# A change to a kernel

A Trainium2 kernel in raw Bass. Each change is traced through the code before it is run; then its result is given, and at the end why.

## The inputs

From the reference program:

~~~python
D_MODEL = 1024
BATCH = 1
SEQ = 512
DEPTH = 2
GLA_HEADS = 4
GLA_DK = 64
GLA_DV = 128
GLA_RANK = 16
GLA_TAU = 16.0
GLA_CHUNK = 64
DIFF_HEADS = 4
DIFF_DH = 64
DIFF_DV = 2 * DIFF_DH
Q_BLOCK = 128
A_QK = GLA_HEADS * GLA_DK
A_V = GLA_HEADS * GLA_DV
B_QK = DIFF_HEADS * 2 * DIFF_DH
B_V = DIFF_HEADS * DIFF_DV
EVEN_IN = 2 * A_QK + 2 * A_V + GLA_RANK + 2 * B_QK + B_V
EVEN_MIX = A_V + B_V
DIL_PATTERNS = ((128, 1), (512, 4), (2048, 16))
DIL_GROUPS = 3
DIL_HEADS = 4
DIL_DH = 128
ODD_IN = DIL_GROUPS * 3 * DIL_HEADS * DIL_DH
ODD_MIX = DIL_HEADS * DIL_DH
D_FF = 2816
CONV_W = 3
EPS = 1e-6
N_EVEN = (DEPTH + 1) // 2
N_ODD = DEPTH // 2
GRID_W = 64
CTX_LEN = 256
HEAD_DIM = 64
ATTN_WIDTH = D_MODEL // 2
N_Q_HEADS = ATTN_WIDTH // HEAD_DIM
N_KV_HEADS = 2
Q_GROUP = N_Q_HEADS // N_KV_HEADS
KV_WIDTH = N_KV_HEADS * HEAD_DIM
ATTN_SCALE = HEAD_DIM ** -0.5
ROPE_THETA = 10000.0
POOL_WINDOWS = (2, 4, 8, 16)
POOL_WIDTH = D_MODEL - ATTN_WIDTH
CHUNK = 128
N_MOD = 9
def setup_inputs(seed=0):
    out = dict(first_inputs(seed))
    for name, value in second_inputs(seed + 1).items():
        if name != "x":
            out[name + "_2"] = value
    return out
def setup_inputs(seed=0):
    import zlib
    import numpy as np
    out = dict(_drawn_inputs(seed))
    spreads = {}
    factors = {'norm_ffn': 2.999,
     'ev_b_a': 2.961,
     'ev_gla_gain': 6.311,
     'ev_dq_gain': 4.566,
     'ev_dk_gain': 4.969,
     'ev_lq1': 6.184,
     'ev_lk1': 8.0,
     'ev_diff_gain': 4.793,
     'od_q_gain': 8.0,
     'od_k_gain': 8.0,
     'ffn_conv_b': 6.192,
     'ctx_2': 8.0,
     'c_ctx_2': 4.253,
     'b_mod_2': 5.589,
     'norm_g_2': 3.245,
     'qk_norm_g_2': 8.0,
     'pool_scale_2': 8.0,
     'v_norm_g_2': 21.575,
     'b_sp_2': 31.081,
     'ev_lq2': 8.0,
     'ev_lk2': 8.0}
    for name, (base, spread) in spreads.items():
        noise = np.random.default_rng([zlib.crc32(name.encode()), seed]).standard_normal(out[name].shape)
        drawn = base * np.exp(spread * noise) if base else spread * noise
        out[name] = __import__('jax').numpy.asarray(drawn.astype(out[name].dtype))
    for name, factor in factors.items():
        out[name] = (out[name] * factor).astype(out[name].dtype)
    return out
~~~

## The kernel

This version passes the check below. Parts that the changes do not touch are left out, as marked.

~~~python
from contextlib import ExitStack
import numpy as np
import concourse.bass as bass
from concourse import mybir
F32 = mybir.dt.float32
F32R = mybir.dt.float32r
U32 = mybir.dt.uint32
ALU = mybir.AluOpType
ACT = mybir.ActivationFunctionType
AX_X = mybir.AxisListType.X
P = 128
D = 1024
# ... lines 13 to 18 left out
SLAB = 2048
WPOOL = 512
HW = SLAB // 2
# ... lines 22 to 28 left out
SEVEN = ('ffn00', 'ffn01', 'ffn10', 'ffn11')
SEVEN_RUNS = [(6, 10), (10, 18), (18, FC)]
def slab_of_chunk(c):
    return c if c < 10 else c + 4 if c < 18 else c + 8
PLAN = {}
_n = 0
for _name, _k in [("even_in", 13), ("even_out", 4), ("conv0", 34), ("odd_in0", 9), ("odd_in1", 9), ("odd_out", 4),
                  ("conv1", 34), ("ctx_ffn", 34), ("ffn00", 34), ("a_in", 4), ("ctx_kv", 1), ("a_in2", 1),
                  ("a_out", 4), ("ffn01", 34), ("ffn10", 34), ("c_in", 8), ("c_out", 4), ("ffn11", 34)]:
    PLAN[_name] = (_n, _k)
    _n += _k
NSLAB = _n
NORM_ROUND = {"mix0": None, "cffn0": ("even", 0), "mix1": ("conv0", 2), "cffn1": ("odd", 0), "ctx0": None,
              "m00": ("conv1", 2), "ctx1": ("ctx_ffn", 2), "m01": ("ffn00", 2), "m02": ("a", 0), "m10": ("ffn01", 2),
              "m11": ("ffn10", 2), "m12": ("c", 0)}
NORM = {n: i for i, n in enumerate(NORM_ROUND)}
HALVED = {"cffn0": ("even_out", 0, "conv0"), "mix1": ("conv0", 30, "odd_in0"), "cffn1": ("odd_out", 0, "conv1"),
          "m01": ("ffn00", 30, "a_in"), "m02": ("a_out", 0, "ffn01"), "m10": ("ffn01", 30, "ffn10"),
          "m11": ("ffn10", 30, "c_in"), "m12": ("c_out", 0, "ffn11")}
EXTRA = {}
for _name, (_last, _i, _next) in HALVED.items():
    assert PLAN[_next][0] == PLAN[_last][0] + _i + 4
    for _j in range(2):
        EXTRA[PLAN[_next][0] + _j] = _j
SHORT = {PLAN["odd_out"][0] + _i: 4 * 256 for _i in range(4)}
for _name in ("conv0", "conv1", "ctx_ffn", "ffn00", "ffn01", "ffn10", "ffn11"):
    for _i in range(30, 34):
        SHORT[PLAN[_name][0] + _i] = 6 * 256
def columns_of(s):
    end = SHORT.get(s, SLAB)
    return (end // 2 if end <= SLAB // 2 else SLAB // 2), end
# ... lines 60 to 67 stand in the diff
    return row.rearrange("p (r n) -> p r n", r=4)[:, :, a // 4:(a + HS) // 4]
def by_class(norm, run):
    return run.rearrange("p (n r) -> p r n", r=4) if norm in IN_CLASSES else run
def class_blocks(norm, run):
    return run.rearrange("p (r n) -> p r n", r=4) if norm in IN_CLASSES else run
PAD_MID = 200
RSTD_SLOT = {n: 1 if n == "m00" else 0 for n in NORM}
TOKENS = {n: CTX if n in ("ctx0", "ctx1") else S for n in NORM}
SUMS = {n: [(c, 0, S) for c in range(4)] + [(c, a, a + HS) for a in (0, HS) for c in range(4, 8)] if n in HALVED
        else [(c, 0, TOKENS[n]) for c in range(8)] for n in NORM}
# ... lines 78 to 90 left out
for _name, _k in [("even", 1), ("conv0", 3), ("odd", 1), ("conv1", 3), ("ctx_ffn", 3), ("ffn00", 3), ("a", 1),
                  ("ffn01", 3), ("ffn10", 3), ("c", 1), ("ffn11", 3)]:
# ... lines 93 to 97 left out
SPLIT = {}
_n = 0
for _name, _k in [("mix0", 16), ("even", 8), ("cffn0", 16), ("conv0", FC), ("mix1", 16), ("odd", 4), ("cffn1", 16),
                  ("conv1", FC), ("ctx0", 8), ("ctx_ffn", FC), ("ffn00", FC), ("m01", 16),
                  ("a", 8), ("m02", 16), ("ffn01", FC), ("m10", 16), ("ffn10", FC), ("m11", 16), ("c", 8), ("m12", 16),
                  ("ffn11", FC)]:
    SPLIT[_name] = (_n, _k)
# ... lines 105 to 123 left out
SILU_CH = {n: FC * i for i, n in enumerate(["conv0", "conv1", "ctx_ffn", "ffn00", "ffn01", "ffn10", "ffn11"])}
CONV_CH = {"conv0": 0, "conv1": FC}
NBLOCK = 2 * N_MOD * DC
class Run:
    def __init__(self, name, r, first, end):
        self.name, self.r = name, r
        self.c0, self.n = first, end - first
        self.k0 = PLAN[name][0] + slab_of_chunk(first)
        self.e = self.k0 + self.n - 1
        self.base = 0
    def slabs(self):
        return range(self.k0, self.k0 + self.n)
    def chunk(self, k):
        return self.c0 + k - self.k0
    def at(self, per, k, i):
        return per * (self.base + k - self.k0) + i
    def hi(self, k, what):
        return self.at(3, k, {"A21": 1, "Z": 2, "XY": 3}[what])
    def lo(self, k, what):
        if k == self.k0:
            return 4 * self.base - self.r + {"A21": 1, "XY": 2, "W": 3}[what]
        return 4 * self.base - self.r + 4 * (k - self.k0) + {"A21": 0, "XY": 1, "Z": 2, "W": 3}[what]
# ... lines 146 to 151 left out
    def product(self, k, what):
        if what == "Q1" and k == self.k0:
# ... lines 154 to 158 left out
RUNS = []
_n = 0
for _name in SEVEN:
    for _a, _b in SEVEN_RUNS:
        RUNS.append(Run(_name, len(RUNS), _a, _b))
        RUNS[-1].base = _n
        assert RUNS[-1].k0 % 2 == 1
        _n += _b - _a
RUN_AT = {r.k0: r for r in RUNS}
W_X, W_A12, W_W, W_Y, W_A22, W_A21, W_Z = 0, 512, 1024, SLAB, SLAB + 512, SLAB + 1024, SLAB + 1536
R_A11, R_A12, R_A22, R_A21 = 0, 512, 1024, 1536
MOD = {"conv0": (0, 44, 66, (3, 3)), "conv1": (22, 90, 112, (2, 0)), "ffn00": (None, None, 120, (3, 3))}
GROUP_ENDS = {"conv0": (16, FC), "conv1": (16, FC), "ffn00": (10, 18)}
# ... lines 172 to 188 left out
assert sorted(MOD_ORDER) == list(range(NBLOCK))
def build(nc, w_rank, stream, mod_stream, c_rows, params, xT, ctxT, keep, k_even, k_odd, k_a, w_a2, pool_w, w_spT, b_sp, out):
    def ts(i, n):
        return bass.ts(i, n)
    with ExitStack() as es:
# ... lines 194 to 206 left out
        raw = sb("raw", [P, 2, SLAB])
        whi = sb("whi", [P, 2, SLAB], F32R)
        wlo = sb("wlo", [P, 2, SLAB], F32R)
        stg_r, sq_r = scope([("stg_r", [P, 2, S], F32R), ("sq_r", [P, 2, S], F32R)])
        stg = sb("stg", [P, 2, S])
# ... lines 212 to 283 left out
        whi_half = sem("whi_half")
        wlo_done = sem("wlo_done")
        wlo_pool_done = sem("wlo_pool_done")
# ... lines 287 to 289 left out
        hi_done = sem("hi_done")
        lo_done = sem("lo_done")
# ... lines 292 to 379 left out
        def slab_of(name, i=0):
            return PLAN[name][0] + i
# ... lines 382 to 387 left out
        def w_hi(s):
            return xhi[:, EXTRA[s]] if s in EXTRA else whi[:, s % 2]
        def w_lo(s):
            return xlo[:, EXTRA[s]] if s in EXTRA else wlo[:, s % 2]
# ... lines 392 to 404 left out
        def mid_of(c):
            i = c if c < 10 else c - 8 if c < 16 else c - 16
            return (mid_hi[:, 0, i], mid_lo[:, 0, i]) if i < 8 else (mx_hi[:, i - 8], mx_lo[:, i - 8])
# ... lines 408 to 423 left out
        def _(sp):
            sp.dma_start(raw[:, 0, 0:NRANK], w_rank).then_inc(raw_loaded[0], 16)
            sp.dma_start(raw[:, 1, 0:HW], stream[0][:, 0:HW]).then_inc(raw_first, 16)
            for c in range(DC):
                sp.dma_start(x[:, c, :], xT[c * P:(c + 1) * P, :]).then_inc(x_loaded[c], 16)
                if c == 0:
                    sp.dma_start(raw[:, 1, HW:], stream[0][:, HW:]).then_inc(raw_loaded[1], 16)
            def load(s, slot, at):
                sp.wait_ge(wlo_done, s - 1)
                sp.wait_ge(wlo_pool_done, s - 1)
                sp.dma_start(raw[:, slot, :], at).then_inc(raw_loaded[slot], 16)
# ... lines 435 to 441 left out
            first = slab_of("conv1", 8)
            loads(2, first)
            sp.wait_ge(stg_ready, SPLIT["conv1"][0] + 1)
            sp.dma_start(cx[:], ctxT.rearrange("(c p) t -> p c t", p=P)).then_inc(ctx_loaded, 16)
            loads(first, NSLAB)
            for c in range(DC):
                sp.wait_ge(x_written, written(("ffn11", 2), c))
# ... lines 449 to 451 left out
        def _(pe):
            mm = nc.tensor.matmul
            def slab_split(s):
                pe.wait_ge(whi_done, s + 1)
                pe.wait_ge(wlo_done, s + 1)
                pe.wait_ge(wlo_pool_done, s + 1)
# ... lines 458 to 471 left out
            def unit_ready(norm, u):
                pe.wait_ge(hi_done, SPLIT[norm][0] + u + 1)
                pe.wait_ge(lo_done, SPLIT[norm][0] + u + 1)
# ... lines 475 to 518 left out
            def slab_out(s, slot, a_hi, a_lo, K, T, js=(0, 1), split0=None, after={}, banks=None):
                slab_split(s)
                for kc in range(K):
                    if split0 is not None:
                        pe.wait_ge(hi_done, split0 + kc + 1)
                        pe.wait_ge(lo_done, split0 + kc + 1)
# ... lines 525 to 587 left out
            def slabs(s0, n, a_hi, a_lo, K, T, split0=None):
                peel = min(2, n) if split0 is not None else 0
                for i in range(peel):
                    slab_out(s0 + i, (s0 + i) % 2, a_hi, a_lo, K, T, split0=split0 if i == 0 else None)
                if (n - peel) // 2 > 1:
                    with pe.Fori(0, (n - peel) // 2) as i:
                        for j in range(2):
                            s = s0 + peel + j
                            slab_out(s + 2 * i, s % 2, a_hi, a_lo, K, T)
                    rest = s0 + peel + (n - peel) // 2 * 2
                else:
                    rest = s0 + peel
                for s in range(rest, s0 + n):
                    slab_out(s, s % 2, a_hi, a_lo, K, T)
# ... lines 602 to 626 left out
            def down_slab(s, chunks, split0=None, js=(0, 1)):
                slab_split(s)
                for kc, c in enumerate(chunks):
                    if split0 is not None:
                        pe.wait_ge(hi_done, split0 + c + 1)
                        pe.wait_ge(lo_done, split0 + c + 1)
# ... lines 633 to 682 left out
            def ffn_seven(name, middle=None):
                s, n0 = slab_of(name), SPLIT[name][0]
                runs = [r for r in RUNS if r.name == name]
                for i in range(0 if middle else 2, runs[0].c0):
                    slab_out(s + i, (s + i) % 2, h_hi, h_lo, DC, S)
                    if middle and i == 1:
                        stat(middle, 0)
                seven_products(runs[0])
                for i in range(4):
                    down_slab(runs[0].e + 1 + i, range(0, 8), split0=n0 if i == 0 else None)
                seven_products(runs[1])
                for i in range(4):
                    down_slab(runs[1].e + 1 + i, range(8, 16), split0=n0 if i == 0 else None)
                seven_products(runs[2])
            def head_stats(name, tiles, width, T=S):
                for i in tiles:
                    n = HN[name][0] + i
                    o = aux[n % 2][:, 0:T]
                    if n not in PARTS:
                        pe.wait_ge(hn["sq"], n + 1)
                        mm(o, mean_of[width], sq[:, n % 2, 0:T], start=True, stop=True).then_inc(hn["stat"], 1)
# ... lines 704 to 709 left out
                    mm(o, mean_r[width][:], sq_lo(n, T), start=False, stop=True).then_inc(hn["stat"], 1)
# ... lines 711 to 869 left out
            for ps in range(2):
# ... lines 871 to 889 left out
                def odd_mix(n):
                    hh, r = ODD_U[n % 8]
                    if r == 0 and n // 4 >= 2:
                        pe.wait_ge(stg_ready, SPLIT["odd"][0] + n // 4 - 1)
# ... lines 894 to 990 left out
            def a_mix(p):
                j, t = A_U[2 * p]
                if t == 0 and j >= 1:
                    pe.wait_ge(stg_ready, SPLIT["a"][0] + j)
# ... lines 995 to 1017 left out
            pe.wait_ge(stg_ready, SPLIT["a"][0] + 7)
# ... lines 1019 to 1047 left out
        def _(act):
# ... lines 1049 to 1054 left out
            def split_next(s, i2=0, halves=(0, 1)):
                if s + 2 < NSLAB:
# ... lines 1057 to 1059 left out
                    if 0 in halves:
                        A(whi[:, s % 2, 0:mid], raw[:, s % 2, 0:mid], ACT.Copy).then_inc(whi_half, 1)
                    if 1 in halves:
                        A(whi[:, s % 2, mid:end], raw[:, s % 2, mid:end], ACT.Copy).then_inc(whi_done, 1)
# ... lines 1064 to 1075 left out
            def split_extra(s):
                act.wait_ge(raw_loaded[s % 2], 16 * (s // 2 + 1))
                A(w_hi(s)[:, 0:HW], raw[:, s % 2, 0:HW], ACT.Copy).then_inc(whi_half, 1)
                A(w_hi(s)[:, HW:], raw[:, s % 2, HW:], ACT.Copy).then_inc(whi_done, 1)
# ... lines 1080 to 1093 left out
            def unit_hi(norm, u):
# ... lines 1095 to 1101 left out
                if shift is None:
                    A(dst, y, ACT.Copy).then_inc(hi_done, 1)
                else:
                    A(dst, y, ACT.Identity, bias=shift).then_inc(hi_done, 1)
# ... lines 1106 to 1138 left out
            def split_hi(n, dst, T=S):
                act.wait_ge(stg_ready, n + 1)
                A(dst, stg[:, n % 2, 0:T], ACT.Copy).then_inc(hi_done, 1)
# ... lines 1142 to 1182 left out
            def ffn(name, kind, T, layer, middle=None, early=None, each=None):
                s0, n0 = slab_of(name), SPLIT[name][0]
                def chunk(s, slot, c, i2, n, dst):
# ... lines 1186 to 1213 left out
                    A(dst, stg[:, b, 0:T], ACT.Copy).then_inc(hi_done, 1)
# ... lines 1215 to 1252 left out
            def run_first(run):
# ... lines 1254 to 1256 left out
                A(fhi[:, W_A21:W_A21 + 512], raw[:, k % 2, R_A21:R_A21 + 512], ACT.Copy).then_inc(str_hi, 1)
# ... lines 1258 to 1260 left out
                A(fhi[:, W_A22:W_A22 + 512], raw[:, k % 2, R_A22:R_A22 + 512], ACT.Copy).then_inc(str_first_hi, 1)
            def run_second(run):
# ... lines 1263 to 1265 left out
                A(fhi[:, W_A12:W_A12 + 512], raw[:, k % 2, R_A12:R_A12 + 512], ACT.Copy).then_inc(whi_half, 1)
                act.wait_ge(wlo_pool_done, k + 1)
# ... lines 1268 to 1270 left out
            def take_a(run, k):
                act.wait_ge(str_prod, run.product(k, "Q1"))
                if run.base or k > run.k0:
                    act.wait_ge(str_block, run.block(k - 1, "C21") if k > run.k0 else 3 * run.base)
# ... lines 1275 to 1282 left out
            def ffn_seven(name, middle=None, late=None):
                s0, n0 = slab_of(name), SPLIT[name][0]
                runs = [r for r in RUNS if r.name == name]
                def silu_table():
                    A(small[:, 63:64], par[:, PC["eps"]:PC["eps"] + 1], ACT.Silu)
                def mid_high(c):
                    act.wait_ge(stg_ready, n0 + c + 1)
                    A(mid_of(c)[0], stg[:, (n0 + c) % 2, :], ACT.Copy).then_inc(hi_done, 1)
# ... lines 1291 to 1303 left out
                def seven(run, k):
                    c = run.chunk(k)
                    n, last = n0 + c, k == run.e
                    if not last:
                        act.wait_ge(str_prod, run.product(k, "Q1"))
                        act.wait_ge(raw_loaded[(k + 1) % 2], 16 * ((k + 1) // 2 + 1))
                        A(fhi[:, W_A21:W_A21 + 512], raw[:, (k + 1) % 2, R_A21:R_A21 + 512], ACT.Copy).then_inc(str_hi, 1)
                    act.wait_ge(str_prod, run.product(k, "Q7"))
                    if run.base or k > run.k0:
                        act.wait_ge(str_block, run.block(k - 1, "C12") if k > run.k0 else 3 * run.base)
# ... lines 1314 to 1317 left out
                    if run.base or k > run.k0:
                        act.wait_ge(str_block, run.block(k - 1, "C11") if k > run.k0 else 3 * run.base)
                    A(copy_b, acc[k % 2][0][:, 0:HS], ACT.Copy).then_inc(str_copy, 1)
                    if not last:
# ... lines 1322 to 1324 left out
                        A(whi[:, :, W_X:W_X + 512], xy, ACT.Copy).then_inc(str_hi, 1)
                    else:
# ... lines 1327 to 1329 left out
                        A(whi[:, (k + 1) % 2, 0:mid], raw[:, (k + 1) % 2, 0:mid], ACT.Copy).then_inc(whi_half, 1)
                        A(whi[:, (k + 1) % 2, mid:end], raw[:, (k + 1) % 2, mid:end], ACT.Copy).then_inc(whi_done, 1)
# ... lines 1332 to 1334 left out
                    if not last:
                        take_a(run, k + 1)
                        act.wait_ge(str_prod, run.product(k, "Q4"))
                        A(whi[:, :, W_A12:W_A12 + 512], raw_a2(k + 1), ACT.Copy).then_inc(whi_half, 1)
                    act.wait_ge(slab_done, k + 1)
                    A(sg[:, n % 2, HS:], acc[k % 2][0][:, 0:HS], ACT.Silu).then_inc(silu_done, 1)
                    if not last:
                        act.wait_ge(wlo_pool_done, k + 2)
# ... lines 1343 to 1374 left out
            def attention(sems, n0, end, width, ncomp, p_ap, wt_ap, last_slab, after=None, only_first=False,
                          first=True):
# ... lines 1377 to 1413 left out
            A(whi[:, 0, 0:NRANK], raw[:, 0, 0:NRANK], ACT.Copy).then_inc(whi_done, 1)
            act.wait_ge(raw_first, 16)
            A(whi[:, 1, 0:HW], raw[:, 1, 0:HW], ACT.Copy).then_inc(whi_first, 1)
# ... lines 1417 to 1422 left out
            A(whi[:, 1, HW:], raw[:, 1, HW:], ACT.Copy).then_inc(whi_done, 1)
# ... lines 1424 to 1486 left out
            pair_out(slab_of("even_in", 11), bv[:, 0, :], bv[:, 2, :]).then_inc(evac_act, 1)
# ... lines 1488 to 1499 left out
            attention(sem_diff, 0, 16, lambda n: (DIFF_U[n][1] + 1) * P, 2, dtmp[0], dtmp[2], slab_of("even_in", 12), diff_after)
# ... lines 1501 to 1515 left out
            act.wait_ge(slab_done, slab_of("odd_in0"))
            act.dma_start(ko[:], k_odd).then_inc(stage_loaded, 16)
            for ps in range(2):
# ... lines 1519 to 1543 left out
                def odd_hi(j):
                    act.wait_ge(stg_ready, SPLIT["odd"][0] + j + 1)
                    A(h_hi[:, j, :], oo[:, j, :], ACT.Copy).then_inc(hi_done, 1)
# ... lines 1547 to 1549 left out
                attention(sem_odd, 8 * ps, 8 * ps + 8, lambda n: 768, 1, oP, oWT, slab_of(nm, 8), odd_units,
                          first=False)
# ... lines 1552 to 1581 left out
            last_round(slab_of("ctx_ffn", 30), "ctx1", each=m00_units)
            def load_rotation():
                act.dma_start(krot[:], k_a[:, 0:NROT]).then_inc(rot_loaded, 16)
            ffn_seven("ffn00", middle=ctx1_inverse, late=load_rotation)
            halved("m01")
            act.wait_ge(slab_done, slab_of("a_in"))
            act.dma_start(ka[:], k_a[:, NROT:]).then_inc(stage_loaded, 16)
            for i in range(2):
                take("a_in", i, qa[:, 2 * i, :])
                head_step("a", 2 * i, slab_of("a_in", i), [qa[:, 2 * i, :], qa[:, 2 * i + 1, :]])
# ... lines 1592 to 1595 left out
            take("a_in", 2, kall[:, CTX:])
            head_step("a", 4, slab_of("a_in", 2), [kall[:, CTX:]])
# ... lines 1598 to 1600 left out
            A(vall[:, 2:6, :].rearrange("p t n -> p (t n)"), acc[slab_of("a_in", 2) % 2][0][:], ACT.Copy)\
# ... lines 1602 to 1606 left out
            take("a_in", 3, pp[:, 0, 8:8 + S])
# ... lines 1608 to 1636 left out
            n0 = SPLIT["a"][0]
            a_exp(0)
            a_exp(1)
            act.wait_ge(slab_done, slab_of("a_in2") + 1)
            A(pp[:, 2, 8:8 + S], aux[2][:], ACT.Copy).then_inc(evac_act, 1)
            projections_taken(act, "a_in2")
# ... lines 1643 to 1656 left out
            split_next(slab_of("a_in2"))
            halved("m02", ACT.Silu)
            ffn_seven("ffn01")
            halved("m10", ACT.Silu)
            ffn_seven("ffn10")
            halved("m11", ACT.Gelu_apprx_tanh)
            def c_u(i):
                s = slab_of("c_in", i if i < 2 else i + 4)
# ... lines 1665 to 1672 left out
            for i in range(2):
                s = slab_of("c_in", 2 + 2 * i)
# ... lines 1675 to 1685 left out
            act.wait_ge(whi_done, slab_of("c_in", 5) + 3)
# ... lines 1687 to 1696 left out
            s = slab_of("c_in", 7)
            act.wait_ge(slab_done, s + 1)
            def c_hi(j):
                act.wait_ge(stg_ready, SPLIT["c"][0] + j + 1)
                A(h_hi[:, j, :], u[:, j, :], ACT.Copy).then_inc(hi_done, 1)
# ... lines 1702 to 1710 left out
            ffn_seven("ffn11")
            last_round(slab_of("ffn11", 30))
        @block.vector
        def _(dve):
            V = nc.vector
            step = [0]
            def link(ins):
                step[0] += 1
                ins.then_inc(dve_step, 1)
                dve.wait_ge(dve_step, step[0])
            def split_next(s, i2=0, halves=(0, 1)):
                if s + 2 < NSLAB:
                    mid, end = columns_of(s + 2)
                    if 0 in halves and pool_part(s) < mid:
# ... lines 1725 to 1731 stand in the diff
                    w = slice(mid, end)
                    V.tensor_tensor(wlo[:, s % 2, w], raw[:, s % 2, w], whi[:, s % 2, w].bitcast(F32),
                                    ALU.subtract).then_inc(wlo_done, 1)
            def stg_free(n):
                if n >= 2:
                    dve.wait_ge(hi_done, n - 1)
# ... lines 1738 to 1745 stand in the diff
            def add_square(norm, k):
                c, a, b = SUMS[norm][k]
                dve.wait_ge(sq_ready, SQ_AT[norm] + k + 1)
                if k >= 2:
                    dve.wait_ge(sum_done, SUM_AT[norm] + k - 1)
                V.tensor_tensor(ss[:, a:b], ss[:, a:b], sq[:, k % 2, a:b], ALU.add).then_inc(sum_done, 1)
            def unit_y(norm, u):
                c, a, b = UNITS[norm][u]
                n = SPLIT[norm][0]
# ... lines 1755 to 1757 left out
                if free > 0:
                    dve.wait_ge(hi_done, free)
                    dve.wait_ge(lo_done, free)
# ... lines 1761 to 1764 left out
            def unit_lo(norm, u):
                c, a, b = UNITS[norm][u]
                dve.wait_ge(hi_done, SPLIT[norm][0] + u + 1)
# ... lines 1768 to 1771 left out
                if shift is None:
                    V.tensor_tensor(dst, y, hi, ALU.subtract).then_inc(lo_done, 1)
                else:
                    V.scalar_tensor_tensor(out=dst, in0=y, scalar=shift, in1=hi, op0=ALU.add, op1=ALU.subtract)\
                        .then_inc(lo_done, 1)
# ... lines 1777 to 1801 left out
            def halved(norm, gate):
# ... lines 1803 to 1809 left out
                split_extra(s0 + 4)
# ... lines 1811 to 1814 left out
                split_extra(s0 + 5)
# ... lines 1816 to 1836 left out
            def residual(s, r, T, gate):
# ... lines 1838 to 1840 left out
                for j in range(2):
                    if j and s[0] + i == NSLAB - 1:
                        dve.wait_ge(slab_done, NSLAB + 1)
# ... lines 1844 to 1857 left out
            def w_low_two(at, src):
                w = slice(at, at + 512)
                return V.tensor_tensor(wlo[:, :, w], src, whi[:, :, w].bitcast(F32), ALU.subtract)
            def sum_xy(run, k):
                r = raw[:, k % 2]
# ... lines 1863 to 1865 left out
            def sum_z(run, k):
                dve.wait_ge(str_sum, run.sums(k, "XY"))
                V.tensor_tensor(zw[:, 0], xy[:, 0], raw[:, k % 2, R_A21:R_A21 + 512], ALU.add).then_inc(str_sum, 1)
            def sum_w(run, k):
                dve.wait_ge(str_sum, run.sums(k, "Z"))
                V.tensor_tensor(zw[:, 1], zw[:, 0], raw[:, k % 2, R_A22:R_A22 + 512], ALU.add).then_inc(wlo_pool_done, 1)
            def run_first(run):
                k = run.k0
# ... lines 1874 to 1878 left out
                w_low(W_A21, raw[:, k % 2, R_A21:R_A21 + 512]).then_inc(str_lo, 1)
                sum_z(run, k)
                dve.wait_ge(wlo_pool_done, k)
# ... lines 1882 to 1887 left out
                w_low(W_A22, raw[:, k % 2, R_A22:R_A22 + 512])
            def run_second(run):
                k = run.k0
                dve.wait_ge(str_hi, run.hi(k, "XY"))
                w_low(W_X, xy[:, 0]).then_inc(str_lo, 1)
                dve.wait_ge(whi_half, k - 1)
                w_low(W_A12, raw[:, k % 2, R_A12:R_A12 + 512]).then_inc(wlo_done, 1)
# ... lines 1895 to 1903 left out
            def ffn_seven(name, gate, early=None, middle=None):
                s0, n0 = slab_of(name), SPLIT[name][0]
                runs = [r for r in RUNS if r.name == name]
# ... lines 1907 to 1938 left out
                        dve.wait_ge(t_hi_done, 4 * SEVEN.index(name) + j + 1)
                        V.tensor_tensor(t_lo[:, i, :], t_sum[i], t_hi[:, i, :].bitcast(F32), ALU.subtract)\
                            .then_inc(t_lo_done, 1)
                def free(n):
                    dve.wait_ge(hi_done, n - 1)
                    dve.wait_ge(lo_done, n - 1)
                def normal(c):
                    s, n = s0 + slab_of_chunk(c), n0 + c
                    dve.wait_ge(silu_done, SILU_CH[name] + c + 1)
# ... lines 1948 to 1953 stand in the diff
                        t_second()
                    if c == 3:
                        t_low()
                def mid_low(c):
                    dve.wait_ge(hi_done, n0 + c + 1)
                    dve.wait_ge(lo_done, n0 + c)
                    V.tensor_tensor(mid_of(c)[1], stg[:, (n0 + c) % 2, :], mid_of(c)[0].bitcast(F32), ALU.subtract)\
                        .then_inc(lo_done, 1)
                def seven(run, k):
# ... lines 1963 to 1966 left out
                    if not last:
                        sum_xy(run, k + 1)
                        dve.wait_ge(str_hi, run.hi(k + 1, "A21"))
                        w_low(W_A21, raw[:, (k + 1) % 2, R_A21:R_A21 + 512]).then_inc(str_lo, 1)
                        sum_z(run, k + 1)
                    if k > run.k0:
                        mid_low(c - 1)
                    dve.wait_ge(str_prod, run.product(k, "Q2"))
                    dve.wait_ge(str_copy, run.copy(k, "A"))
                    if run.base + k - run.k0:
                        dve.wait_ge(str_silu, run.base + k - run.k0)
# ... lines 1978 to 1992 left out
                    dve.wait_ge(str_silu, run.base + k - run.k0 + 1)
                    dve.wait_ge(str_block, run.block(k, "C11"))
                    free(n)
                    V.tensor_tensor(stg[:, n % 2, 0:HS], sg[:, n % 2, 0:HS], c11, ALU.mult)
                    if not last:
                        dve.wait_ge(whi_half, k)
                        w_low_two(W_A12, raw_a2(k + 1)).then_inc(wlo_done, 1)
                    dve.wait_ge(silu_done, SILU_CH[name] + c + 1)
                    V.tensor_tensor(stg[:, n % 2, HS:], sg[:, n % 2, HS:], c12, ALU.mult).then_inc(stg_ready, 1)
# ... lines 2002 to 2004 left out
                    else:
                        next_split(k)
                        mid_low(c)
                for c in range(runs[0].c0):
# ... lines 2009 to 2011 left out
                for r, run in enumerate(runs):
                    for k in run.slabs():
# ... lines 2014 to 2033 left out
            def mod_bias(name):
                up_at, extra_at, down_at, rounds = MOD[name]
                dve.wait_ge(mod_col, MOD_END[name])
                runs = [(down_at, 4 * sum(rounds), 1)]
                if up_at is not None:
                    runs += [(up_at, FC, 2), (extra_at, FC, 1)]
                for m0, n, ws in runs:
# ... lines 2041 to 2056 left out
            def ffn(name, kind, T, layer, gate, middle=None, early=None, each=None):
                s0, n0 = slab_of(name), SPLIT[name][0]
                def chunk(s, slot, c, i2, n):
                    b = n % 2
                    g, v = acc[slot][0], acc[slot][1]
                    if kind == "conv":
                        wc = PC["conv_w"] + layer * 3 * 2 * FC
                        k0 = CONV_CH[name] + c
                        for h, (buf, ps) in enumerate(((cg, g), (cv, v))):
                            dve.wait_ge(center_done, 2 * k0 + h + 1 + 2 * i2)
                            for tap, sh in ((1, 1), (0, 2)):
                                if sh == 2:
                                    dve.wait_ge(tap_done, 4 * k0 + 2 * h + 1 + 4 * i2)
# ... lines 2070 to 2074 left out
                        dve.wait_ge(tap_done, 4 * k0 + 4 + 4 * i2)
# ... lines 2076 to 2086 left out
                    dve.wait_ge(hi_done, n - 1 + i2)
                    dve.wait_ge(lo_done, n - 1 + i2)
                    V.tensor_tensor(stg[:, b, 0:T], sg[:, b, 0:T], right, ALU.mult).then_inc(stg_ready, 1)
# ... lines 2090 to 2358 left out
            pair_out(slab_of("even_in", 11), bv[:, 1, :], bv[:, 3, :]).then_inc(evac_dve, 1)
# ... lines 2360 to 2367 left out
            def diff_lo(j):
                dve.wait_ge(hi_done, n0 + 5 + j)
                V.tensor_tensor(h_lo[:, 4 + j, :], stg[:, (n0 + j) % 2, :], h_hi[:, 4 + j, :].bitcast(F32),
                                ALU.subtract).then_inc(lo_done, 1)
            for j in range(4):
# ... lines 2373 to 2376 left out
                V.tensor_copy(stg[:, (n0 + 4 + j) % 2, :], bq[:, j, :]).then_inc(stg_ready, 1)
# ... lines 2378 to 2383 left out
            for ps in range(2):
# ... lines 2385 to 2387 left out
                def odd_out(i):
# ... lines 2389 to 2418 left out
                def odd_lo(j):
                    dve.wait_ge(hi_done, SPLIT["odd"][0] + j + 1)
                    V.tensor_tensor(h_lo[:, j, :], oo[:, j, :], h_hi[:, j, :].bitcast(F32), ALU.subtract)\
                        .then_inc(lo_done, 1)
# ... lines 2423 to 2471 left out
            def a_out(i):
# ... lines 2473 to 2489 left out
            take("a_in", 0, qa[:, 1, :])
            square_lo("a", 0)
            square_lo("a", 1)
            take("a_in", 1, qa[:, 3, :])
# ... lines 2494 to 2497 left out
            a_out(0)
            a_out(1)
            dve.wait_ge(ctx_normed, 8)
            for c in range(8):
# ... lines 2502 to 2504 left out
                if c == 3:
# ... lines 2506 to 2508 left out
                    take("a_in", 2, v_rows[:, CTX:])
                    square_lo("a", 4)
            for i in range(2):
                a_out(2 + i)
# ... lines 2513 to 2516 left out
            take("a_in", 3, pp[:, 1, 8:8 + S])
            a_out(4)
# ... lines 2519 to 2527 left out
            n0 = SPLIT["a"][0]
            def a_take(j):
# ... lines 2530 to 2532 left out
                V.tensor_copy(stg[:, (n0 + k) % 2, :], aux[3][:]).then_inc(stg_ready, 1)
            def pool_out(g):
# ... lines 2535 to 2537 left out
                V.tensor_scalar(stg[:, (n0 + 3 + g) % 2, :], acc[g // 2][g % 2][:], par[:, pc:pc + 1], None, ALU.mult)\
# ... lines 2539 to 2559 left out
            take("a_in2", 0, pp[:, 3, 8:8 + S])
            projections_taken(dve, "a_in2")
# ... lines 2562 to 2573 left out
            split_next(slab_of("a_in2"))
            halved("m02", 2)
            ffn_seven("ffn01", 3,
                early=lambda: adapt([(5, 1, 0, 0), (6, 1, 1, 0)], [(4, 1, 0, 0), (5, 1, 1, 0)]))
            halved("m10", 3)
            ffn_seven("ffn10", 4, early=lambda: adapt([(7, 1, 2, 0)], [(6, 1, 2, 0)]))
            halved("m11", 4)
            for i in range(7):
                s = slab_of("c_in", i)
# ... lines 2583 to 2590 left out
            n0 = SPLIT["c"][0]
# ... lines 2592 to 2602 left out
            def c_lo(j):
                dve.wait_ge(hi_done, n0 + j + 1)
                V.tensor_tensor(h_lo[:, j, :], u[:, j, :], h_hi[:, j, :].bitcast(F32), ALU.subtract).then_inc(lo_done, 1)
# ... lines 2606 to 2614 left out
            split_next(slab_of("c_in", 7))
            halved("m12", 5)
            ffn_seven("ffn11", 6)
            last_round("ffn11", S, 6)
        @block.gpsimd
        def _(pool):
            G = nc.gpsimd
            step = [0]
            def link(ins):
                step[0] += 1
                ins.then_inc(pool_step, 1)
                pool.wait_ge(pool_step, step[0])
            def split_w(slot, half_at, done_at, wd):
                pool.wait_ge(whi_half, half_at)
# ... lines 2629 to 2655 stand in the diff
                    n = SPLIT[name][0] + c
                    pool.wait_ge(hi_done, n + 1)
                    G.tensor_tensor(h_lo[:, c, 0:T], stg[:, n % 2, 0:T], h_hi[:, c, 0:T].bitcast(F32), ALU.subtract)\
                        .then_inc(lo_done, 1)
            def ffn(name, T):
                s0, n0 = slab_of(name), SPLIT[name][0]
                def up(s, c0, cnt, slot_mid):
                    with pool.Fori(0, cnt // 2) as i:
                        for j in range(2):
                            split_w((s + j) % 2, s + j + 1 + 2 * i, s + j + 1 + 2 * i, pool_part(s0))
                            pool.wait_ge(hi_done, n0 + c0 + j + 1 + 2 * i)
                            dst = mid_lo[:, slot_mid, bass.ds(2 * i + j, 1), 0:T]
                            if T == CTX:
                                dst = mid_hi[:, slot_mid, bass.ds(2 * i + j, 1), T:]
                            G.tensor_tensor(dst,
# ... lines 2671 to 2697 stand in the diff
                .then_inc(wlo_pool_done, 1)
            pool.wait_ge(whi_done, 2)
# ... lines 2700 to 2706 stand in the diff
                if j == 0:
                    pool.wait_ge(hn["out"], HN["gla"][0] + 4)
                if j >= 2:
                    pool.wait_ge(hi_done, n0 + j - 1)
                    pool.wait_ge(lo_done, n0 + j - 1)
                G.tensor_tensor(stg[:, (n0 + j) % 2, :], gt[:, j, :], sag[:, j, :], ALU.mult).then_inc(stg_ready, 1)
# ... lines 2713 to 2727 stand in the diff
            for g, win in enumerate(POOL_WINDOWS):
                src, k, bufs = pp[:, g, :], 1, [pa, pb]
                while k < win:
                    dst, a = bufs[0][:], 2 * k - 1
                    link(G.tensor_tensor(dst[:, a:W], src[:, a:W], src[:, a - k:W - k], ALU.add))
                    src, k, bufs = dst, 2 * k, bufs[::-1]
                off = 8 + win // 2 - 1
                link(G.tensor_tensor(pd[:, g, :], src[:, off:off + S], ka[:, g * S:(g + 1) * S],
# ... lines 2736 to 2748 stand in the diff
        a = np.concatenate([a, np.zeros(P - a.size, np.float32)])
    return a.reshape(-1, P).T
def slab(w, cols):
    part = np.concatenate([w[:, a:b] for a, b in cols], axis=1)
    out = np.zeros((8 * P, 256), np.float32)
    out[:part.shape[0], :part.shape[1]] = part
    return out.reshape(8, P, 256).transpose(1, 0, 2).reshape(P, SLAB)
def slab_halves(w, cols):
    part = np.concatenate([w[:, a:a + 256] for a in cols], axis=1).astype(np.float32)
    return [part[h:h + HW // 2].reshape(4, P, S).transpose(1, 0, 2).reshape(P, SLAB) for h in (0, HW // 2)]
def seven_slab(up, c):
    val, gate = up[:, FF + c * P:FF + c * P + P], up[:, c * P:c * P + P]
    half = HW // 2
    blocks = [val[:half], val[half:], gate[half:], gate[:half]]
    return np.concatenate([b.reshape(4, P, P).transpose(1, 0, 2).reshape(P, 4 * P) for b in blocks], axis=1)
def ffn_slabs_seven(up, down):
    (a0, b0), (a1, b1), (a2, b2) = GROUPS
    first = SEVEN_RUNS[0][0]
    def ups(a, b):
        return [slab(up, [(c * P, c * P + P), (FF + c * P, FF + c * P + P)]) if c < first else seven_slab(up, c)
# ... lines 2769 to 2781 left out
def weight_stream(i):
# ... lines 2783 to 2809 left out
    assert len(s) == NSLAB - 1
# ... lines 2811 to 2837 left out
def constants():
# ... lines 2839 to 2869 left out
    for g, w in enumerate(POOL_WINDOWS):
        count = np.clip(t + w // 2, 0, S) - np.clip(t - w // 2, 0, S)
        a[:, NROT + g * S:NROT + (g + 1) * S] = 1.0 / count
# ... lines 2873 to 2900 left out
~~~

## The check

Each version is built for the chip and then run in the instruction-level simulator with its race detector on. The run must end, and the outputs must be finite and agree with the reference within bounds. A version can fail by a data race, a semaphore race, a deadlock, NaN or inf, wrong values, a read of memory that it has not written, or a refusal by the build. The simulator fills memory that was never written with NaN and refuses most reads of bytes that still belong to an earlier tile. The race detector takes semaphore waits and drains, with what follows from them, as order. Queue order serves between TensorE's matmuls and transposes, except in the row-tile case below; on another engine it does not order a compute instruction's write after an earlier compute instruction's read, whatever the distance. It also counts as data races, when nothing orders them, two engines on one PSUM bank and 32-partition quadrant, reads included; two matmuls from different row tiles of one tiling mode into one bank and quadrant; and two Pool instructions in which different Q7 cores both read or both write the same 16 partitions, the cores being counted from each operand's start partition. A wait on an engine's compute instruction covers its earlier compute instructions. Most reads of SBUF or PSUM bytes last written under another tensor's name are refused, padding included.

## Change 1, to the kernel above

~~~diff
--- before.py
+++ after.py
@@ -60,8 +60,11 @@
 HS = S // 2
 IN_CLASSES = ("mix1",)
 def pool_part(s):
-    first, count = PLAN["ctx_ffn"]
-    return WPOOL // 2 if first <= s < first + count else WPOOL
+    for name, width in (("conv0", WPOOL), ("conv1", WPOOL), ("ctx_ffn", WPOOL // 2)):
+        first, count = PLAN[name]
+        if first <= s < first + count:
+            return width
+    return 0
 def half_cols(norm, row, a):
     if norm not in IN_CLASSES:
         return row[:, a:a + HS]
@@ -1725,7 +1728,12 @@
                         dve.wait_ge(whi_half, s + 1 + i2)
                         dve.wait_ge(slab_done, s + 1 + i2)
                         w = slice(pool_part(s), mid)
-                        V.tensor_tensor(wlo[:, s % 2, w], raw[:, s % 2, w], whi[:, s % 2, w].bitcast(F32), ALU.subtract)
+                        if pool_part(s - 1) and not pool_part(s):
+                            dve.wait_ge(wlo_pool_done, s + 2)
+                        part = V.tensor_tensor(wlo[:, s % 2, w], raw[:, s % 2, w], whi[:, s % 2, w].bitcast(F32),
+                                               ALU.subtract)
+                        if not pool_part(s):
+                            part.then_inc(wlo_pool_done, 1)
                     if 1 not in halves:
                         return
                     dve.wait_ge(whi_done, s + 3 + i2)
@@ -1738,8 +1746,9 @@
                     dve.wait_ge(lo_done, n - 1)
             def split_extra(s):
                 dve.wait_ge(whi_half, s - 1)
-                V.tensor_tensor(w_lo(s)[:, WPOOL:HW], raw[:, s % 2, WPOOL:HW], w_hi(s)[:, WPOOL:HW].bitcast(F32),
-                                ALU.subtract)
+                dve.wait_ge(wlo_pool_done, s)
+                V.tensor_tensor(w_lo(s)[:, 0:HW], raw[:, s % 2, 0:HW], w_hi(s)[:, 0:HW].bitcast(F32), ALU.subtract)\
+                    .then_inc(wlo_pool_done, 1)
                 dve.wait_ge(whi_done, s + 1)
                 V.tensor_tensor(w_lo(s)[:, HW:], raw[:, s % 2, HW:], w_hi(s)[:, HW:].bitcast(F32),
                                 ALU.subtract).then_inc(wlo_done, 1)
@@ -1948,6 +1957,7 @@
                     free(n)
                     V.tensor_tensor(stg[:, n % 2, :], sg[:, n % 2, :], acc[s % 2][1], ALU.mult).then_inc(stg_ready, 1)
                     next_split(s)
+                    mid_low(c)
                     if c == 1:
                         t_first()
                     if c == 2:
@@ -2629,27 +2639,9 @@
                 pool.wait_ge(slab_done, done_at)
                 G.tensor_tensor(wlo[:, slot, 0:wd], raw[:, slot, 0:wd], whi[:, slot, 0:wd].bitcast(F32), ALU.subtract)\
                     .then_inc(wlo_pool_done, 1)
-            def split_extra(s):
-                pool.wait_ge(whi_half, s - 1)
-                G.tensor_tensor(w_lo(s)[:, 0:WPOOL], raw[:, s % 2, 0:WPOOL], w_hi(s)[:, 0:WPOOL].bitcast(F32),
-                                ALU.subtract).then_inc(wlo_pool_done, 1)
             def splits(s0, n):
-                if s0 + n - 1 + 2 in EXTRA:
-                    n -= 2
-                    assert s0 + n + 2 in EXTRA
-                    splits(s0, n)
-                    for s in range(s0 + n + 2, s0 + n + 4):
-                        split_extra(s)
-                    return
-                loop = max(0, min(n, NSLAB - 2 - s0)) // 2
-                if loop > 1:
-                    with pool.Fori(0, loop) as i:
-                        for j in range(2):
-                            split_w((s0 + j) % 2, s0 + j + 1 + 2 * i, s0 + j + 1 + 2 * i, pool_part(s0))
-                else:
-                    loop = 0
-                for s in range(s0 + 2 * loop, s0 + n):
-                    if s + 2 < NSLAB:
+                for s in range(s0, s0 + n):
+                    if s + 2 not in EXTRA:
                         split_w(s % 2, s + 1, s + 1, pool_part(s))
             def split_h(name, T=S, first=0, count=8):
                 for c in range(first, first + count):
@@ -2671,27 +2663,12 @@
                                             stg[:, (n0 + c0 + j) % 2, 0:T].unsqueeze(1),
                                             mid_hi[:, slot_mid, bass.ds(2 * i + j, 1), 0:T].bitcast(F32),
                                             ALU.subtract).then_inc(lo_done, 1)
+                pool.wait_ge(wlo_pool_done, s0 + 2)
                 up(s0, 0, 8, 0)
                 up(s0 + 8, 8, 8, 1)
                 splits(s0 + 16, 4)
                 up(s0 + 20, 16, 6, 0)
                 splits(s0 + 26, 4)
-                splits(s0 + 30, 4)
-            def ffn_seven(name):
-                s0, n0 = slab_of(name), SPLIT[name][0]
-                runs = [r for r in RUNS if r.name == name]
-                in_run = {k for r in runs for k in r.slabs()}
-                def split_after(s):
-                    if s + 2 < NSLAB and s + 2 not in in_run:
-                        split_w(s % 2, s + 1, s + 1, pool_part(s0))
-                def mid_low(c):
-                    pool.wait_ge(hi_done, n0 + c + 1)
-                    G.tensor_tensor(mid_of(c)[1], stg[:, (n0 + c) % 2, :], mid_of(c)[0].bitcast(F32), ALU.subtract)\
-                        .then_inc(lo_done, 1)
-                for s in range(s0, s0 + 30):
-                    split_after(s)
-                    if s < runs[0].k0:
-                        mid_low(s - s0)
                 splits(s0 + 30, 4)
             pool.wait_ge(whi_done, 1)
             G.tensor_tensor(wlo[:, 0, HR:NRANK], raw[:, 0, HR:NRANK], whi[:, 0, HR:NRANK].bitcast(F32), ALU.subtract)\
@@ -2700,7 +2677,6 @@
             at = slice(HW, HW + WPOOL)
             G.tensor_tensor(wlo[:, 1, at], raw[:, 1, at], whi[:, 1, at].bitcast(F32), ALU.subtract)\
                 .then_inc(wlo_pool_done, 1)
-            splits(slab_of("even_in"), 12)
             projections_taken(pool, "even_in")
             n0 = SPLIT["even"][0]
             for j in range(4):
@@ -2713,15 +2689,9 @@
                 if j:
                     split_h("even", first=j - 1, count=1)
             split_h("even", first=3, count=1)
-            splits(slab_of("even_in", 12), 1)
-            splits(slab_of("even_out"), 4)
             ffn("conv0", S)
-            splits(slab_of("odd_in0"), 18)
-            splits(slab_of("odd_out"), 4)
             ffn("conv1", S)
             ffn("ctx_ffn", CTX)
-            ffn_seven("ffn00")
-            splits(slab_of("a_in"), 5)
             projections_taken(pool, "a_in2")
             pool.wait_ge(stage_loaded, 80)
             W = 16 + S
@@ -2736,13 +2706,6 @@
                                      ALU.mult))
                 G.tensor_tensor(pd[:, g, :], pd[:, g, :], pp[:, g, 8:8 + S], ALU.subtract).then_inc(poolm["diff"], 1)
             split_h("a")
-            splits(slab_of("a_in2"), 1)
-            splits(slab_of("a_out"), 4)
-            ffn_seven("ffn01")
-            ffn_seven("ffn10")
-            splits(slab_of("c_in"), 8)
-            splits(slab_of("c_out"), 4)
-            ffn_seven("ffn11")
 def columns(a):
     a = np.asarray(a, np.float32).reshape(-1)
     if a.size < P:
~~~

### Trace

1. The diff, hunk by hunk:
 - `pool_part`: 512 for conv0 and conv1, 256 for ctx_ffn, 0 elsewhere.
 - Vector `split_next`: its first-half subtraction into `wlo` may start at column 0 and then increments `wlo_pool_done`. One new wait stands at a Pool-to-Vector handover.
 - Vector `split_extra`: writes columns 0:HW of `xlo`, waits `wlo_pool_done >= s` and increments it.
 - Vector `normal(c)`: gains `mid_low(c)` (reads `stg` and mid hi, writes mid lo, increments `lo_done`).
 - Pool `split_extra` goes; `splits` becomes a flat loop that skips EXTRA targets.
 - Pool `ffn`: waits `wlo_pool_done >= s0 + 2`. Pool `ffn_seven` goes.
 - Remaining hunks: the Pool calls to `splits` and `ffn_seven` outside the three loops go.

2. Count convention. Pool increments once for slab 0 and once for slab 1. Slab s then leaves the count at s+1, which is what `pe.wait_ge(wlo_pool_done, s + 1)` in `slab_split` needs. Vector `split_next(s)` makes slab s+2, moving s+2 to s+3. `split_extra(s)` makes slab s, moving s to s+1, and its wait on s fits. Loads wait for s-1, the count after slab s-2, whose raw slot they overwrite. The numbers agree.

3. Coverage for widths. With part 0, Vector writes 0:mid and then mid:end. For odd_out slabs `SHORT` is 1024, so mid is 512. Formerly 512 < 512 was false and Pool did all of 0:mid; now 0 < 512 holds and Vector writes and increments. For down slabs mid is 768 (1536 // 2)? `columns_of` gives `end // 2 if end <= SLAB // 2`, and 1536 exceeds 1024, so mid is 1024. No column is lost in either case. In conv0, Pool writes 0:512 and Vector 512:1024; in ctx_ffn the border is 256. Both use `pool_part` inside the same PLAN range, so they meet exactly.

4. Does Pool enter conv0 in order? Let b be conv0's first slab, 17. HALVED puts 17 and 18 in EXTRA. Vector makes even_out's last slab 16 in `split_next(14)`, count 17. `split_extra(17)` waits 17 and gives 18; `split_extra(18)` gives 19. Pool waits `s0 + 2` = 19, then `split_w` waits `whi_half` 18 and `slab_done` 18 and makes slab 19, count 20. The handover is ordered by the new wait. The same holds at conv1, whose first two slabs are also EXTRA.

5. Middle and end of conv0. In `up`, i=1, j=0: `whi_half` and `slab_done` 20, slab 21. Up slabs 8+8, four down, 6 up, four down, four down make 34 steps. The last `splits(47, 4)` visits 47..50: 47 and 48 make 49 and 50; 49 and 50 target 51 and 52, in EXTRA, and are skipped. Count is 51. Vector's `split_extra(51)` waits 51, so it follows Pool's increment; then 52 gives count 53. `split_next(51)` sees `pool_part(50)` nonzero and waits 53, already met by its own order. No stuck wait.

6. conv1 into ctx_ffn has no EXTRA targets, so conv1's `splits(s0+30, 4)` makes ctx_ffn 0 and 1, and Pool's new wait is then met by Pool's own increments. ctx_ffn's last four make its slabs 32, 33 and ffn00's 0, 1. Vector's `split_next(ffn00)` waits `s + 2`, exactly Pool's last increment, before adding its own. If a hardware loop uses that s as its base, the constant wait stays satisfied on later trips. This handover closes.

7. The start has no such wait: is Vector's increment for slab 2 ordered after Pool's for slab 1? `split_next(0)` has `pool_part(-1)` = 0, so it waits only `whi_half` 1 and `slab_done` 1. Pool's slab-1 piece follows `pool.wait_ge(whi_done, 2)`. If the TensorE finishes slab 0 having waited only for count 1, Vector's increment may supply the 2 that slab 1 and `load(3)` wait for: a semaphore race. If slabs 0 and 1 are fed together as mix0 units arrive, `slab_done` 1 already follows a wait for 2. The early `raw_first` and `whi_first` for half of slab 1 fit joint feeding, since slab 0 alone would need every unit first. The TensorE's opening lines and Vector's opening are left out, so this remains open.

8. Seven-product FFNs. `sum_w` already increments on Vector; `run_first` waits count k = k0. For ffn00's first run k0 = s0+6; slab s0+5 comes from `normal(3)`'s `next_split`, earlier on the same queue if `run_first` is called after it. Run-end slab e+1 was Pool's through `split_after(e-1)`. Its Vector half must come through a call in left-out lines; if that goes through `split_next(e-1)`, the new increment is included. A custom copy there would leave the count one short. ACT has an explicit last branch for k+1, so this cannot be closed from print; `next_split(k)` for e+2 is visible.

9. `mid_low` in `normal`. For c=0 it waits `hi_done >= n0+1` and `lo_done >= n0`; stage 0 was announced before, by `then_inc(stg_ready, 1)`. ACT's `mid_high(0)` waits that and increments. Next, `free(n0+2)` needs `lo_done` n0+1, given by `mid_low(0)`. For c=5, `normal(5)` gives `lo_done` n0+6. `seven` at k0 skips its `c-1` call, because `k > run.k0` is false; the next one starts with c=6 and `lo_done` n0+6. None is doubled or missed. Each slab's `next_split(s)` precedes the wait for ACT, so TensorE can proceed even if ACT postpones `mid_high(c)` past the following silu. Could ACT wait for `t_first`'s sums before `mid_high(1)`? Those ACT lines are left out; nothing printed shows such a cycle.

10. Hazards of operands. `mid_low` reads `stg`, written by Vector with a mult: `hi_done` follows ACT, which waited on `stg_ready`, so that completion is covered. Mid lo is fp32r written by Vector's subtraction, as in the `seven` calls. Overwriting an earlier mid lo follows ACT's write of the paired hi chunk, though ACT's deeper waits are not printed. The new `wlo` 0:512 writes follow `slab_done`, and `raw` and `whi` are covered by `whi_half`. All operands are SBUF and start at partition 0, so legal on Vector.

11. Removed Pool waits. `split_h("even")` overwrites `h_lo`; formerly `splits(even_in, 12)` implied `slab_done` 12. Now `projections_taken(pool, "even_in")` and `hi_done` remain, the latter after ACT's overwrite of the paired `h_hi`. For "a", `projections_taken(pool, "a_in2")` and `stage_loaded` 80 precede the window sums; `hi_done` precedes each `h_lo` write. The projections helper's body is unseen, but its name and place match the needed guard.

12. Weighing. Coverage and every handover in the body close by explicit waits. The riskiest new access is the shared increment of `wlo_pool_done`; `pool.wait_ge(wlo_pool_done, s0 + 2)` and Vector's `s + 2` wait close it later on. What remains is step 7's opening pair, a possible semaphore race, and step 8's seam, a possible hang. Neither is shown by printed lines. The forecast is a pass, with the opening as the main doubt.

Verdict before the run: it passes the check (chance of passing: 64 in 100).

### Result

The version failed with a semaphore race.

~~~text
SemaphoreRace: DVE (I-25672) increments semaphore 105:wlo_pool_done from 2 to 3 and is not ordered after SP (I-35156)'s wait for it >= 2, which can be met by Pool (I-34521) (incremented it to 2) and also by this update: on hardware the wait may pass after either.
~~~

## Trying a fix

Step 7 found this fault. SP's wait for `wlo_pool_done` >= 2 belongs to `load(3)`, Pool's increment to 2 is slab 1's piece, and the DVE increment from 2 to 3 is likely `split_next(0)`'s new `part.then_inc`. It needs a wait for Pool's 2 before it.

~~~diff
--- before.py
+++ after.py
@@ -1729,5 +1729,5 @@
                         dve.wait_ge(slab_done, s + 1 + i2)
                         w = slice(pool_part(s), mid)
-                        if pool_part(s - 1) and not pool_part(s):
+                        if s == 0 or pool_part(s - 1) and not pool_part(s):
                             dve.wait_ge(wlo_pool_done, s + 2)
                         part = V.tensor_tensor(wlo[:, s % 2, w], raw[:, s % 2, w], whi[:, s % 2, w].bitcast(F32),
~~~

With `s == 0`, Vector waits for `wlo_pool_done >= 2` before its first increment, which is then ordered after both Pool increments that the SP wait counts. Pool's piece waits only for `whi_done` 2, which likely precedes the `whi_half` 1 already awaited, so no cycle is expected. No count changes. Step 8's count for slab e+1 rests on left-out lines and is the main remaining risk of a hang, beside orderings that Pool's removed waits once supplied. Chance of passing: 76 in 100.

The patched version passed the check.

The run confirms that a Vector wait for Pool's 2 ends the race; the patched version was not run on a chip. The patch cures the fault by supplying the missing order, and gives up the start of slab 2's first half, and of what Vector queues after it, before Pool's slab-1 piece ends. The forecast's placing of `whi_done` 2 before `whi_half` 1 guesses at left-out lines; the run shows no deadlock. No other printed handover needs mending.

## Why change 1 failed

The deciding rule is that an increment which a wait did not count, but by which that wait can also be met, is safe only when ordered after that wait or after the increments that it counted. It comes from the message and from how waits for at least a count work.

Before the change Pool alone incremented in `split_w` and its opening pieces, so its own sequence kept the counts apart there.

A chip could be harmed: the code lets SP's DMA overwrite `raw` slot 1 while Pool still reads it for slab 1. Whether timing ever exposes this is not run.

The trace in hindsight. Step 7 reached the exact place, then offered an escape, that slabs 0 and 1 are fed together so that `slab_done` 1 follows a wait for 2. Nothing printed established that, and the message refutes it: a TensorE wait for 2 before `slab_done` 1 would have ordered Vector's increment after Pool's. The printed `slab_split` waits for only s + 1, which is 1 for slab 0. The hunk itself guards changes of incrementing engine, yet the first such change, from Pool's opening pieces to Vector at s = 0, has no guard.

Step 12 then named this the main doubt and still forecast a pass, although it was the one handover to Vector without an explicit wait; its claim covered only "every handover in the body". Step 2's "The numbers agree" is right as a total but says nothing about which engine supplies each unit. The possible hang in step 8 is not in the patched version, which ran to its end with the same lines there.

To carry over. When increments of a counting semaphore move to a second engine, check at every handover, the opening included, that the new engine's first increment is ordered after the old engine's last, or after every wait that counts on that last one; a guard computed from the previous index needs its first index worked by hand.
